# A change to a kernel

A Trainium2 kernel in raw Bass. Each change is traced through the code before it is run; then its result is given, and at the end why.

## The inputs

From the reference program:

~~~python
D_MODEL = 1024
BATCH = 1
SEQ = 512
DEPTH = 1
DEC_BATCH = 8
DEC_SEQ = 16
PAST_LEN = 256
CHUNK = 64
D_MIX = D_MODEL
D_CONV = D_MIX // 2
CONV_W = 3
N_HEADS = 8
HEAD_DIM = (D_MIX - D_CONV) // N_HEADS
N_KV_HEADS = 2
GROUP = N_HEADS // N_KV_HEADS
ROT_DIM = HEAD_DIM // 4
ROPE_THETA = 500000.0
N_IDX_HEADS = 8
IDX_DIM = 64
IDX_ROT_DIM = IDX_DIM // 4
TOP_K = 256
Q_BLOCK = 128
D_FF = 2816
EPS = 1e-6
SPLITS = (D_CONV, D_CONV, D_CONV,
          N_HEADS * HEAD_DIM, N_KV_HEADS * HEAD_DIM, N_KV_HEADS * HEAD_DIM,
          N_IDX_HEADS * IDX_DIM, IDX_DIM, N_IDX_HEADS)
D_IN = sum(SPLITS)
SPLIT_POINTS = tuple(int(s) for s in np.cumsum(SPLITS)[:-1])
kernel_name = 'hybrid_conv_dsa_macaron_stream_step'
_drawn_inputs = setup_inputs
def setup_inputs(seed: int = 0) -> dict:
    key = jax.random.key(seed)
    ks = jax.random.split(key, 24)
    f32 = jnp.float32
    nrm = lambda k, shape, s: jax.random.normal(k, shape, f32) * s
    gain = lambda k, n: 1.0 + nrm(k, (DEPTH, n), 0.02)
    return {
        'x_prompt': nrm(ks[0], (BATCH, SEQ, D_MODEL), 1.0),
        'x_sample': nrm(ks[1], (DEC_BATCH, DEC_SEQ, D_MODEL), 1.0),
        'cache_k': nrm(ks[2], (DEPTH, DEC_BATCH, PAST_LEN, N_KV_HEADS, HEAD_DIM), 1.0),
        'cache_v': nrm(ks[3], (DEPTH, DEC_BATCH, PAST_LEN, N_KV_HEADS, HEAD_DIM), 1.0),
        'cache_idx_k': nrm(ks[4], (DEPTH, DEC_BATCH, PAST_LEN, IDX_DIM), 1.0),
        'state_conv': nrm(ks[5], (DEPTH, DEC_BATCH, CONV_W - 1, D_CONV), 0.5),
        'ffn1_norm': gain(ks[6], D_MODEL),
        'ffn1_w_gate': nrm(ks[7], (DEPTH, D_MODEL, D_FF), D_MODEL ** -0.5),
        'ffn1_w_up': nrm(ks[8], (DEPTH, D_MODEL, D_FF), D_MODEL ** -0.5),
        'ffn1_w_down': nrm(ks[9], (DEPTH, D_FF, D_MODEL), D_FF ** -0.5),
        'mix_norm': gain(ks[10], D_MODEL),
        'w_in': nrm(ks[11], (DEPTH, D_MODEL, D_IN), D_MODEL ** -0.5),
        'conv_w': nrm(ks[12], (DEPTH, CONV_W, D_CONV), CONV_W ** -0.5),
        'q_norm': gain(ks[13], HEAD_DIM),
        'k_norm': gain(ks[14], HEAD_DIM),
        'idx_k_norm': gain(ks[15], IDX_DIM),
        'w_out': nrm(ks[16], (DEPTH, D_MIX, D_MODEL), D_MIX ** -0.5),
        'ffn2_norm': gain(ks[17], D_MODEL),
        'ffn2_w_gate': nrm(ks[18], (DEPTH, D_MODEL, D_FF), D_MODEL ** -0.5),
        'ffn2_w_up': nrm(ks[19], (DEPTH, D_MODEL, D_FF), D_MODEL ** -0.5),
        'ffn2_w_down': nrm(ks[20], (DEPTH, D_FF, D_MODEL), D_FF ** -0.5),
    }
def setup_inputs(seed=0):
    import zlib
    import numpy as np
    out = dict(_drawn_inputs(seed))
    spreads = {}
    factors = {'ffn1_norm': 3.549,
     'q_norm': 25.371,
     'k_norm': 8.607,
     'idx_k_norm': 3.037,
     'ffn2_norm': 8.0}
    for name, (base, spread) in spreads.items():
        noise = np.random.default_rng([zlib.crc32(name.encode()), seed]).standard_normal(out[name].shape)
        drawn = base * np.exp(spread * noise) if base else spread * noise
        out[name] = __import__('jax').numpy.asarray(drawn.astype(out[name].dtype))
    for name, factor in factors.items():
        out[name] = (out[name] * factor).astype(out[name].dtype)
    return out
~~~

## The kernel

This version passes the check below. Parts that the changes do not touch are left out, as marked.

~~~python
from contextlib import ExitStack
import numpy as np
import concourse.bass as bass
from concourse import mybir
F32 = mybir.dt.float32
F32R = mybir.dt.float32r
BF16 = mybir.dt.bfloat16
ALU = mybir.AluOpType
ACT = mybir.ActivationFunctionType
AX = mybir.AxisListType
P = 128
D = 1024
C = D // P
F = 2816
NF = F // P
SEQ, NB, NT, PAST = 512, 8, 16, 256
TOK = SEQ + NB * NT
TT = TOK // P
HALF = TOK // 2
HD = 64
# ... lines 21 to 26 left out
SD = PAST + P
TAKEN = -3.4e38
NEVER = -3.0e38
OFF = -1.0e30
# ... lines 31 to 36 stand in the diff
NJ = TT * len(TOK_N)
TOK_BANKS = (0, 1, 2, 3, 4, 5, 0, 1, 2, 3, 7, 0, 1, 2, 3)
X_PARTS = ((0, 1), (1, 2), (2, 4), (4, 6), (6, 8))
# ... lines 40 to 55 stand in the diff
        rbc = sb("rbc", [P, TOK])
        sqacc = sb("sqacc", [P, TOK])
# ... lines 58 to 75 left out
        ident_bf = bft[:, 8, :]
        gain = lambda s, c: sm[:, 8 * s + c:8 * s + c + 1]
# ... lines 78 to 91 stand in the diff
        qit_k = sb("qit_k", [P, 4 * TOK])
        q_all = sb("q_all", [P, NG * TOK])
        kt = sb("kt", [P, TOK])
        kit = sb("kit", [P, TOK])
        ikc_v = sb("ikc_v", [P, 2048])
# ... lines 97 to 104 stand in the diff
        stat = sb("stat", [P, 3 * 40])
        head_ss = sb("head_ss", [P, 55])
# ... lines 107 to 113 left out
        qt = q_all[:, 0:4 * SEQ].rearrange("p (j t) -> p j t", j=4)
        qt_s = q_all[:, 4 * SEQ:].rearrange("p (b j t) -> p j b t", b=NB, j=4)
# ... lines 116 to 122 stand in the diff
        rot = [(sqacc if n < 2 else sq)[:, 320 * (n % 2):320 * (n % 2) + 320] for n in range(4)]
        score_at = {1: 0, 2: 256, 3: 640, 4: 1152}
# ... lines 125 to 132 left out
        raw_in = [sem("raw_in0"), sem("raw_in1")]
# ... lines 134 to 137 left out
        quarter_hi = sem("quarter_hi")
        hi_ready = sem("hi_ready")
# ... lines 140 to 145 stand in the diff
        sq_added = sem("sq_added")
        colsum_done = sem("colsum_done")
# ... lines 148 to 152 left out
        glu_g_ready = sem("glu_g_ready")
        glu_free = sem("glu_free")
        tanh_ready = sem("tanh_ready")
        glu_m_ready = sem("glu_m_ready")
        hid_ready = sem("hid_ready")
        hh_ready = sem("hh_ready")
        hl_ready = sem("hl_ready")
        res_added = sem("res_added")
# ... lines 161 to 163 left out
        proj_evac = sem("proj_evac")
# ... lines 165 to 262 left out
        def wait_unit_used(eng, U):
            if U < U_TOK:
                eng.wait_ge(unit_done, U + 1)
# ... lines 266 to 269 left out
            else:
                eng.wait_ge(proj_job, NPROJ + 4 * (U - U_OUT) + 4)
# ... lines 272 to 279 left out
        def attended(buf, t):
# ... lines 281 to 286 stand in the diff
        @block.sync
        def _(sp):
            def load(U, slot, src, n, wait=True):
# ... lines 290 to 298 stand in the diff
                            load_x(sp, i + 1)
                    load(1, 1, gu[1], 2048, wait=False)
# ... lines 301 to 314 stand in the diff
                load(U, U % 2, wconv[n], 2048)
            for n, U in enumerate(range(U_OUT, U_FFN2)):
                load(U, U % 2, wout[n], 2048)
            sp.wait_ge(k_ready, 1)
            sp.wait_ge(ki_ready, 1)
            sp.wait_ge(conv_done, 4)
            sp.wait_ge(tok_evac, NJ)
            sp.dma_start(k_out, zkv[:, :, 0:128]).then_inc(kv_stored, 16)
# ... lines 323 to 329 stand in the diff
            sp.wait_ge(kv_stored, 64)
            sp.wait_ge(y_stored, 16 * C)
        @block.tensor
        def _(pe):
# ... lines 334 to 347 left out
            def column_sums(stage):
                pe.wait_ge(sq_added, (C - 1) * (stage + 1))
                for t in range(TT):
                    mm = pe.matmul(ps[:, 7, t:t + 1], sqacc[:, t * P:(t + 1) * P], ones[:, 0:1],
                                   start=True, stop=True)
                mm.then_inc(colsum_done, 1)
# ... lines 354 to 360 left out
            def glu_part(slot, m, c):
                b = 4 * slot + 2 * m
                return token_halves((b, b + 1), weight(wh, slot, 8 * m + c), weight(wl, slot, 8 * m + c),
                                    xh[:, c, :], xl[:, c, :], c == 0, c == C - 1)
            def glu_unit(slot):
                for m in range(2):
# ... lines 367 to 372 stand in the diff
                    order = [(f, j) for j in range(4) for f in range(2)]
                for f, j in order:
                    if first and f == 0:
                        pe.wait_ge(*bank_waits[j])
                    mm = token_halves((2 * j, 2 * j + 1), weight(wh, slot, 4 * f + j),
# ... lines 378 to 381 left out
                    if last and f == 1 and j < 3:
                        mm.then_inc(down_done, 1)
                mm.then_inc(unit_done, 1)
            def ffn(k):
                stage, base = 2 * k, U_FFN2 * k
                if k:
                    pe.wait_ge(lo_ready, base + 1)
                for part, (cs, m) in enumerate((cs, m) for cs in (range(0, 4), range(4, 8)) for m in range(2)):
                    if k == 0:
                        pe.wait_ge(*((part_lo, part + 1) if part < 3 else (lo_ready, 1)))
                    if k and cs[0] == 0:
                        pe.wait_ge(proj_evac, NPROJ + 2 * NOUT - 1 + m)
                    for c in cs:
# ... lines 395 to 397 left out
                        mm = glu_part(0, m, c)
                    if k and part == 2:
                        column_sums(stage)
                mm.then_inc(unit_done, 1)
                pe.wait_ge(lo_ready, base + 2)
# ... lines 403 to 408 left out
                pe.wait_ge(rbc_ready, stage + 1)
# ... lines 410 to 425 stand in the diff
                down(9, slot=1)
                down(10, last=True, slot=0)
                down(11, first=True, slot=1, bank_waits=[(res_added, C * k + j + 1) for j in range(4)])
# ... lines 429 to 436 left out
            def tok_part(g, half, t, i):
                U, J = U_TOK + 2 * g + half, TT * g + t
                c = 4 * half + i
                mm = three(ps[:, TOK_BANKS[J], 0:TOK_N[g]], xh[:, c, t * P:(t + 1) * P],
# ... lines 441 to 454 left out
            def turn_token_tile(job, pieces):
                wait_bank_free(pe, job)
                for i, piece in enumerate(pieces):
                    mm = pe.transpose(ps[:, bank(job), i * P:(i + 1) * P], piece, ident)
# ... lines 459 to 486 left out
            def proj_part(b, c):
                U = U_CONV + b // 2 if b < NPROJ else U_OUT + (b - NPROJ) // 4
# ... lines 489 to 665 left out
        def _(act):
            def copy(out, in_, scale=1.0):
                return nc.scalar.activation(out, in_, ACT.Copy, scale=scale)
            def split_hi(U, k, slot, n):
                act.wait_ge(raw_in[slot], 16 * (k + slot))
                copy(wh[:, slot, 0:n], raw[:, slot, 0:n]).then_inc(hi_ready, 1)
            def operand_hi(stage, c):
                copy(xh[:, c, :], x[:, c, :], scale=gain(stage, c)).then_inc(xh_ready, 1)
            def square(stage, c):
                if stage and c == 0:
                    act.wait_ge(bcast_done, stage)
                if c > 2:
                    act.wait_ge(sq_added, (C - 1) * stage + c - 2)
                dst = sqacc if c == 0 else (sq, sq_odd)[c % 2]
                nc.scalar.activation(dst[:, :], x[:, c, :], ACT.Square).then_inc(sq_ready, 1)
# ... lines 681 to 691 left out
            def ffn(k):
                base = U_FFN2 * k
                if k == 0:
                    act.wait_ge(small_in, 16)
                for c in range(C):
                    if k == 0:
                        act.wait_ge(x_in[x_part(c)], 16)
                    else:
                        act.wait_ge(proj_evac, NPROJ + NOUT + c + 1)
                        if c >= 4:
                            act.wait_ge(proj_job, NPROJ + 2 * NOUT)
# ... lines 703 to 707 left out
                    if k == 0 and c in (0, 1, 4, 5):
                        i = (0, 1, None, None, 2, 3)[c]
                        act.wait_ge(part_in[i], 16)
                        copy(first_part(wh, i), first_part(raw, i)).then_inc(part_hi if i < 3 else hi_ready, 1)
                if k:
                    mixer_hi(base + 1)
                else:
                    for c in range(2, 4):
                        square(0, c)
                    split_hi(1, 0, 1, 2048)
# ... lines 718 to 759 stand in the diff
            def tok_out(g, t):
                act.wait_ge(tok_job, TT * (2 * g + 1) + t + 1)
                s, p = rstd[:, t:t + 1], ps[:, TOK_BANKS[TT * g + t], :]
# ... lines 763 to 765 left out
                for a, b, dst in pieces:
                    ins = copy(dst, p[:, a:b], scale=s)
                ins.then_inc(tok_evac, 1)
            def turned_out(job, dst, n):
                wait_bank_full(act, job)
                src = ps[:, bank(job), 0:n * P]
                if len(dst.shape) == 3:
                    src = src.rearrange("p (j t) -> p j t", j=n)
                elif len(dst.shape) == 4:
                    src = src.rearrange("p (j b t) -> p j b t", j=n, b=NB)
                copy(dst, src).then_inc(bank_free[bank(job)], 1)
# ... lines 777 to 885 left out
        def _(dve):
# ... lines 887 to 891 left out
            def split_lo(n_ready, slot, n):
                dve.wait_ge(hi_ready, n_ready)
                dve.tensor_tensor(wl[:, slot, 0:n], raw[:, slot, 0:n], wh[:, slot, 0:n].bitcast(F32),
                                  ALU.subtract).then_inc(lo_ready, 1)
# ... lines 896 to 902 left out
            def operand_lo(stage, c):
                dve.wait_ge(xh_ready, C * stage + c + 1)
                dve.scalar_tensor_tensor(out=xl[:, c, :], in0=x[:, c, :], scalar=gain(stage, c),
                                         in1=xh[:, c, :].bitcast(F32), op0=ALU.mult, op1=ALU.subtract)\
                    .then_inc(xl_ready, 1)
# ... lines 908 to 919 left out
            def both(b):
                return ps[:, b:b + 2, 0:HALF]
            def halves(ap):
                return ap.rearrange("p (a b) -> p a b", a=2)
            def add_residual(c, b, scale):
                dve.scalar_tensor_tensor(out=halves(x[:, c, :]), in0=both(b), scalar=scale,
                                         in1=halves(x[:, c, :]), op0=ALU.mult, op1=ALU.add)\
                    .then_inc(res_added, 1)
            def ffn(k):
                base = U_FFN2 * k
                if k == 0:
                    for c in range(C):
                        operand_lo(0, c)
                        if c in (0, 1, 4, 5):
                            i = (0, 1, None, None, 2, 3)[c]
                            dve.wait_ge(*((part_hi, i + 1) if i < 3 else (hi_ready, 1)))
                            dve.tensor_tensor(first_part(wl, i), first_part(raw, i),
                                              first_part(wh, i).bitcast(F32), ALU.subtract)\
                                .then_inc(part_lo if i < 3 else lo_ready, 1)
                    split_lo(2, 1, 2048)
                else:
                    for c in range(4, C):
                        operand_lo(2, c)
                    mixer_lo(base + 1)
# ... lines 944 to 1002 stand in the diff
                if k == 0:
                    mixer_lo(U_TOK + 1)
            def rotate(z, n, ready):
# ... lines 1006 to 1014 left out
                ins = dve.tensor_tensor(x2, c, d, ALU.add)
                if ready is None:
                    link(ins)
                else:
                    ins.then_inc(ready, 1)
# ... lines 1020 to 1033 left out
            def add_head(t, h):
# ... lines 1035 to 1038 left out
                if h == 0:
                    ins = dve.tensor_scalar(s, r, w, None, ALU.mult)
# ... lines 1041 to 1305 left out
def tables():
# ... lines 1307 to 1313 left out
    return np.concatenate([np.eye(P, dtype=np.float32), cos, sin, same_t, spread, same_b, other], axis=1)
def bf_tables():
# ... lines 1316 to 1318 left out
    return np.concatenate([expand, np.eye(P, dtype=bool)[:, None, :]], axis=1).astype(mybir.dt.np(BF16))
def lay_out(i):
    a = {k: np.asarray(v) for k, v in i.items()}
# ... lines 1322 to 1330 stand in the diff
    tok = np.concatenate([w_in[:, 2816:2888], w_in[:, 2304:2816], w_in[:, 2048:2304], q], axis=1)
    starts = np.cumsum((0,) + TOK_N)
# ... lines 1333 to 1358 left out
OUTS = {"y_out": (P, C, TOK), "k_out": (P, TT, P), "v_out": (P, TT, P), "ik_out": (P, TT, HD),
        "conv_out": (P, 4, NB + 1, 2)}
def build(nc, arrays):
# ... lines 1362 to 1367 stand in the diff
    import concourse.bacc as bacc
# ... lines 1369 to 1381 left out
~~~

## The check

Each version is built for the chip and then run in the instruction-level simulator with its race detector on. The run must end, and the outputs must be finite and agree with the reference within bounds. A version can fail by a data race, a semaphore race, a deadlock, NaN or inf, wrong values, a read of memory that it has not written, or a refusal by the build. The simulator fills memory that was never written with NaN and refuses most reads of bytes that still belong to an earlier tile. The race detector takes semaphore waits and drains, with what follows from them, as order. Queue order serves between TensorE's matmuls and transposes, except in the row-tile case below; on another engine it does not order a compute instruction's write after an earlier compute instruction's read, whatever the distance. It also counts as data races, when nothing orders them, two engines on one PSUM bank and 32-partition quadrant, reads included; two matmuls from different row tiles of one tiling mode into one bank and quadrant; and two Pool instructions in which different Q7 cores both read or both write the same 16 partitions, the cores being counted from each operand's start partition. A wait on an engine's compute instruction covers its earlier compute instructions. Most reads of SBUF or PSUM bytes last written under another tensor's name are refused, padding included.

## Change 1, to the kernel above

~~~diff
--- before.py
+++ after.py
@@ -31,6 +31,12 @@
 MASKED = 1.0e30
 BIG = 3.0e38
 GU, DN = NF, NF
+PLAIN = 4
+PAIRS = (NF - PLAIN) // 2
+SETS = 2 * PAIRS
+TAIL = 16
+DOWN_ORDER = tuple(range(11)) + (0, 1, 4, 5, 2, 3, 6, 7, 8, 9, 10)
+Q4 = 4 * P
 UF = GU + DN
 U_TOK, U_CONV, U_OUT, U_FFN2 = UF, UF + 6, UF + 12, UF + 16
 TOK_N = (420, 420, 512)
@@ -40,16 +46,20 @@
 WARM_UP = 16
 NPROJ, NOUT = 12, 8
 def trunk(nc, xt, gu1, dn1, gu2, dn2, wtok, wconv, wout, small, gains, kcache, vcache, ikcache,
-          conv_past, tables, bf_tables, y_out, k_out, v_out, ik_out, conv_out):
+          conv_past, tables, bf_tables, x_keep, y_out, k_out, v_out, ik_out, conv_out):
     with ExitStack() as ctx:
         def sb(name, shape, dt=F32):
             return ctx.enter_context(nc.sbuf_tensor(name, shape, dt))
         def sem(name):
             return ctx.enter_context(nc.semaphore(name))
         ps = ctx.enter_context(nc.psum_tensor("ps", [P, 8, 512], F32))
+        with ExitStack() as operands_scope:
+            xr = operands_scope.enter_context(nc.sbuf_tensor("xr", [P, C, TOK], F32R))
         x = sb("x", [P, C, TOK])
-        xh = sb("xh", [P, C, TOK], F32R)
-        xl = sb("xl", [P, C, TOK], F32R)
+        with ExitStack() as operands_scope:
+            xh = operands_scope.enter_context(nc.sbuf_tensor("xh", [P, C, TOK], F32R))
+            xl = operands_scope.enter_context(nc.sbuf_tensor("xl", [P, C, TOK], F32R))
+        hid = sb("hid", [P, NF * TOK])
         raw = sb("raw", [P, 2, 2048])
         wh = sb("wh", [P, 2, 2048], F32R)
         wl = sb("wl", [P, 2, 2048], F32R)
@@ -78,14 +88,22 @@
         conv_w = lambda i, j: sm[:, 24 + 3 * i + j:25 + 3 * i + j]
         with ExitStack() as ffn_scope:
             fs = lambda name, shape, dt=F32: ffn_scope.enter_context(nc.sbuf_tensor(name, shape, dt))
-            hid = fs("hid", [P, NF * TOK])
-            glu_g = fs("glu_g", [P, TOK])
-            glu_t = fs("glu_t", [P, TOK])
+            with ExitStack() as sums_scope:
+                xd = sums_scope.enter_context(nc.sbuf_tensor("xd", [P, 5, 2, 2 * TOK], F32))
+            xs = fs("xs", [P, 5, 2, 2 * TOK], F32R)
+            sums = fs("sums", [P, 2 * Q4])
+            quart = fs("quart", [P, 4, HALF])
+            snap = fs("snap", [P, 3, HALF])
             glu_u = fs("glu_u", [P, TOK])
-            hh = fs("hh", [P, 2, 2 * TOK], F32R)
-            hl = fs("hl", [P, 2, 2 * TOK], F32R)
         sq_odd = glu_u
-        zq = sb("zq", [P, TT, 512])
+        glu_t = sqacc
+        hh, hl = xs[:, 0:2, 0, :], xs[:, 0:2, 1, :]
+        wh_flat = wh[:, :, :].rearrange("p s n -> p (s n)")
+        wl_flat = wl[:, :, :].rearrange("p s n -> p (s n)")
+        spare = hid[:, TAIL * TOK:]
+        zq = spare[:, 0:TT * 512].rearrange("p (t n) -> p t n", t=TT)
+        conv_g = spare[:, 4 * TOK:5 * TOK]
+        conv_v = spare[:, 5 * TOK:6 * TOK]
         zkv = sb("zkv", [P, TT, 256])
         zki = sb("zki", [P, TT, P])
         zwi = sb("zwi", [P, TT, 8])
@@ -97,8 +115,6 @@
         score = sb("score", [P, 256 + 384 + 512 + SD + PAD])
         mask = sb("mask", [P, 128 + 256 + 384 + 512 + SD], BF16)
         rp = sb("rp", [P, 2, 512])
-        conv_g = sb("conv_g", [P, TOK])
-        conv_v = sb("conv_v", [P, TOK])
         conv_b = sb("conv_b", [P, TOK])
         conv_u = sb("conv_u", [P, 2 + SEQ + NB * (NT + 2)])
         conv_o = sb("conv_o", [P, 4, TOK])
@@ -116,7 +132,7 @@
         kct = qit_k[:, 0:2048].rearrange("p (b s) -> p b s", b=NB)
         ikct = ikc_v[:, :].rearrange("p (b s) -> p b s", b=NB)
         vc = ikc_v[:, :].rearrange("p (b k d) -> p b k d", b=NB, k=2)
-        zq_flat = zq[:, :, :].rearrange("p t n -> p (t n)")
+        zq_flat = spare[:, 0:TT * 512]
         wt = zq_flat[:, 0:1024].rearrange("p (s n) -> p s n", s=2)
         late_rp = zq_flat[:, 1024:2048].rearrange("p (s n) -> p s n", s=2)
         att = zq_flat[:, 2048:2560]
@@ -140,6 +156,21 @@
         lo_ready = sem("lo_ready")
         unit_done = sem("unit_done")
         down_done = sem("down_done")
+        prod_done = sem("prod_done")
+        snap_ready = sem("snap_ready")
+        sum_ready = sem("sum_ready")
+        set_hi = sem("set_hi")
+        set_lo = sem("set_lo")
+        out_ready = sem("out_ready")
+        quart_tanh = sem("quart_tanh")
+        gated = sem("gated")
+        pair_hid = sem("pair_hid")
+        xn_ready = sem("xn_ready")
+        xt_ready = sem("xt_ready")
+        xo_hi = sem("xo_hi")
+        xo_lo = sem("xo_lo")
+        x_kept = sem("x_kept")
+        x_back = [sem("x_back0"), sem("x_back1")]
         xh_ready = sem("xh_ready")
         xl_ready = sem("xl_ready")
         sq_ready = sem("sq_ready")
@@ -281,6 +312,28 @@
             if t == 4:
                 return buf[:, 4:8, SEQ:TOK].rearrange("p g (b t) -> p b g t", b=NB)
             return buf[:, 4:8, t * P:(t + 1) * P]
+        def operand(i, part):
+            if i < 5:
+                return xs[:, i, part, :].rearrange("p (c t) -> p c t", c=4)
+            side = part if i == 5 else 1 - part
+            return xr[:, 4 * (i - 5):4 * (i - 4), HALF * side:HALF * (side + 1)]
+        def quadrant(i, j):
+            return x[:, 4 * i:4 * (i + 1), HALF * j:HALF * (j + 1)]
+        X_SOURCE = (quadrant(0, 0), quadrant(1, 0),
+                    *(xd[:, i, 1, :].rearrange("p (c t) -> p c t", c=4) for i in range(2, 5)),
+                    quadrant(1, 1), quadrant(1, 0))
+        RING = (0, 1, 2, 3, 4, 6, 5)
+        W_PARTS = ((0, 2), (2, 4), (6, 7), (4, 6))
+        def ring(buf, part):
+            a, b = W_PARTS[part]
+            return buf[:, Q4 * a:Q4 * b]
+        def set_source(slot, part):
+            if part == 1:
+                return sums[:, :]
+            a, b = ((0, 2), None, (1, 2), (2, 4))[part]
+            return raw[:, slot, Q4 * a:Q4 * b]
+        def pair_block(p):
+            return (TAIL + PLAIN + 2 * p) % NF
         def unit_n(U):
             return 4 * TOK_N[(U - U_TOK) // 2] if U < U_CONV else 2048
         block = ctx.enter_context(nc.Block())
@@ -290,9 +343,9 @@
                 if wait:
                     sp.wait_ge(lo_ready, U - 1)
                 sp.dma_start(raw[:, slot, 0:n], src).then_inc(raw_in[slot], 16)
-            def ffn(gu, dn, base):
-                first = 0
-                if base == 0:
+            def ffn(k, gu, dn, kept):
+                base = U_FFN2 * k
+                if k == 0:
                     for i in range(4):
                         sp.dma_start(first_part(raw, i), gu[0][:, part_cols(i)]).then_inc(part_in[i], 16)
                         if i:
@@ -301,14 +354,30 @@
                     for dst, src in ((tab[:, :], tables), (gn[:, :, :], gains), (bft[:, :, :], bf_tables),
                                      (cpast[:, :, :, :], conv_past)):
                         sp.dma_start(dst, src).then_inc(consts_in, 16)
-                    first = 1
-                with sp.Fori(first, GU // 2) as i:
+                else:
+                    for s in range(2):
+                        load(base + s, s, gu[s], 2048)
+                    for c in range(C):
+                        sp.wait_ge(proj_evac, NPROJ + NOUT + c + 1)
+                        sp.dma_start(kept[:, c, :], x[:, c, :]).then_inc(x_kept, 16)
+                with sp.Fori(1, PLAIN // 2 + 1) as i:
                     for s in range(2):
                         load(base + 2 * i + s, s, gu[2 * i + s], 2048)
-                with sp.Fori(0, DN // 2) as i:
+                sp.wait_ge(set_lo, 3 * SETS * k + 3)
+                with sp.Fori(PLAIN // 2 + 1, GU // 2) as i:
+                    for s in range(2):
+                        load(base + 2 * i + s, s, gu[2 * i + s], 2048)
+                for v in range(4):
+                    load(base + GU + v, v % 2, dn[v], 1024)
+                sp.wait_ge(unit_done, UF * k + GU)
+                for v in range(4, 12):
+                    load(base + GU + v, v % 2, dn[v], 1024)
+                    c = v - 4
+                    sp.dma_start(x[:, c, :], kept[:, c, :]).then_inc(x_back[c // 4], 16)
+                with sp.Fori(6, DN // 2) as i:
                     for s in range(2):
                         load(base + GU + 2 * i + s, s, dn[2 * i + s], 1024)
-            ffn(gu1, dn1, 0)
+            ffn(0, gu1, dn1, xt)
             for n, U in enumerate(range(U_TOK, U_CONV)):
                 load(U, U % 2, wtok[n, :, 0:unit_n(U)], unit_n(U))
             for n, U in enumerate(range(U_CONV, U_OUT)):
@@ -323,7 +392,7 @@
             sp.dma_start(v_out, zkv[:, :, 128:256]).then_inc(kv_stored, 16)
             sp.dma_start(ik_out, zki[:, :, 0:HD]).then_inc(kv_stored, 16)
             sp.dma_start(conv_out, cstate[:, :, :, :]).then_inc(kv_stored, 16)
-            ffn(gu2, dn2, U_FFN2)
+            ffn(1, gu2, dn2, x_keep)
             for c in range(C):
                 sp.wait_ge(res_added, C + c + 1)
                 sp.dma_start(y_out[:, c, :], x[:, c, :]).then_inc(y_stored, 16)
@@ -367,6 +436,54 @@
                     for c in range(C):
                         mm = glu_part(slot, m, c)
                 mm.then_inc(unit_done, 1)
+            def partial(out, ah, al, bh, bl, first, last):
+                pe.matmul(out, ah, bh, start=first, stop=False, skip_group_check=True)
+                pe.matmul(out, ah, bl, start=False, stop=False, skip_group_check=True)
+                return pe.matmul(out, al, bh, start=False, stop=last, skip_group_check=True)
+            def product(slot, i, fresh, acc, last=True):
+                out, ah, al = ps[:, 4 * slot + acc, 0:HALF], wh_flat, wl_flat
+                bh, bl, at = operand(i, 0), operand(i, 1), Q4 * RING[i]
+                for c in range(4):
+                    w = slice(at + P * c, at + P * (c + 1))
+                    mm = partial(out, ah[:, w], al[:, w], bh[:, c, :], bl[:, c, :], fresh and c == 0, last and c == 3)
+                return mm
+            def set_unit(k, p, slot, first=False):
+                g = SETS * k + 2 * p + slot
+                U = U_FFN2 * k + PLAIN + 2 * p + slot
+                pe.wait_ge(set_lo, 3 * g + 1)
+                if first:
+                    pe.wait_ge(glu_free, PLAIN * k + 3 + slot)
+                    pe.wait_ge(xo_lo, 7 * k + 1)
+                elif slot == 0:
+                    pe.wait_ge(gated, 4 * (PAIRS * k + p))
+                else:
+                    pe.wait_ge(pair_hid, 4 * (PAIRS * k + p))
+                product(slot, 0, True, 0, last=False).then_inc(prod_done, 1)
+                if first:
+                    pe.wait_ge(xo_lo, 7 * k + 2)
+                product(slot, 1, True, 1).then_inc(prod_done, 1)
+                pe.wait_ge(set_lo, 3 * g + 2)
+                pe.wait_ge(snap_ready, 3 * g + 1)
+                if first:
+                    pe.wait_ge(xo_lo, 7 * k + 3)
+                product(slot, 2, False, 0, last=False).then_inc(prod_done, 1)
+                if first:
+                    pe.wait_ge(xo_lo, 7 * k + 4)
+                product(slot, 3, True, 2, last=False).then_inc(prod_done, 1)
+                pe.wait_ge(lo_ready, U + 1)
+                pe.wait_ge(snap_ready, 3 * g + 2)
+                if first:
+                    pe.wait_ge(xo_lo, 7 * k + 5)
+                product(slot, 4, False, 0, last=False).then_inc(prod_done, 1)
+                pe.wait_ge(set_lo, 3 * g + 3)
+                pe.wait_ge(snap_ready, 3 * g + 3)
+                if first:
+                    pe.wait_ge(xo_lo, 7 * k + 6)
+                product(slot, 5, False, 2).then_inc(prod_done, 1)
+                pe.wait_ge(out_ready, 3 * g + 2)
+                if first:
+                    pe.wait_ge(xo_lo, 7 * k + 7)
+                product(slot, 6, False, 0).then_inc(unit_done, 1)
             def down_unit(slot, first, last, bank_waits=None):
                 order = [(f, j) for f in range(2) for j in range(4)]
                 if last:
@@ -410,16 +527,21 @@
                 for c in range(C):
                     mm = glu_part(1, 1, c)
                 mm.then_inc(unit_done, 1)
-                with pe.Fori(1, GU // 2) as i:
+                for s in range(2):
+                    pe.wait_ge(lo_ready, base + s + 3)
+                    pe.wait_ge(glu_free, PLAIN * k + s + 1)
+                    glu_unit(s)
+                for s in range(2):
+                    set_unit(k, 0, s, first=True)
+                with pe.Fori(1, PAIRS) as i:
                     for s in range(2):
-                        pe.wait_ge(lo_ready, base + 2 * i + s + 1)
-                        pe.wait_ge(glu_free, GU * k + 2 * i + s - 1)
-                        glu_unit(s)
+                        set_unit(k, i, s)
                 def down(v, first=False, last=False, slot=0, bank_waits=None):
                     pe.wait_ge(lo_ready, base + GU + v + 1)
                     pe.wait_ge(hl_ready, DN * k + v + 1)
                     down_unit(slot, first, last, bank_waits)
-                down(0, first=True, slot=0, bank_waits=[(glu_free, GU * (k + 1) - (j < 2)) for j in range(4)])
+                down(0, first=True, slot=0, bank_waits=[(gated, 4 * PAIRS * (k + 1)) if j < 2 else (pair_hid, 4 * PAIRS * (k + 1))
+                                                   for j in range(4)])
                 with pe.Fori(0, 4) as i:
                     down(2 * i + 1, slot=1)
                     down(2 * i + 2, slot=0)
@@ -718,42 +840,123 @@
                     for c in range(4, C):
                         square(0, c)
                 rstd_out(2 * k)
-                def glu_step(u, half, s, n):
-                    act.wait_ge(unit_done, UF * k + u + 1)
-                    split_hi(None, base // 2 + half + 1, s, n)
-                    act.wait_ge(glu_g_ready, GU * k + u + 1)
-                    nc.scalar.activation(glu_t[:, :], glu_g[:, :], ACT.Tanh, scale=0.5).then_inc(tanh_ready, 1)
-                def hidden_hi(pair, tile_pair, s):
+                first = UF * k
+                def plain_tanh(u):
+                    act.wait_ge(glu_g_ready, PLAIN * k + u + 1)
+                    nc.scalar.activation(glu_t[:, :], hid[:, (TAIL + u) * TOK:(TAIL + u + 1) * TOK], ACT.Tanh,
+                                         scale=0.5).then_inc(tanh_ready, 1)
+                def operand_out(i, sem_, count):
+                    act.wait_ge(sem_, count)
+                    copy(operand(i, 0), X_SOURCE[i]).then_inc(xo_hi, 1)
+                def set_hi_of(p, slot, part):
+                    g, h = SETS * k + 2 * p + slot, base // 2 + PLAIN // 2 + p
+                    if part == 0:
+                        act.wait_ge(raw_in[slot], 16 * (h + slot))
+                    else:
+                        act.wait_ge(sum_ready, 4 * g + (None, 3, 4, 2)[part])
+                    copy(ring(wh_flat, part), set_source(slot, part))\
+                        .then_inc(hi_ready if part == 3 else set_hi, 1)
+                def snapshot(p, slot, i):
+                    g = SETS * k + 2 * p + slot
+                    act.wait_ge(prod_done, 6 * g + (1, 3, 4)[i])
+                    if not (isinstance(g, int) and g == 0):
+                        act.wait_ge(out_ready, 3 * g - (2, 0, 1)[i])
+                    copy(snap[:, i, :], ps[:, 4 * slot + (0, 0, 2)[i], 0:HALF]).then_inc(snap_ready, 1)
+                def quarter_tanh(p, i, block):
+                    if i < 3:
+                        act.wait_ge(out_ready, 3 * (SETS * k + 2 * p) + i + 1)
+                        src = hid[:, bass.ds(block * TOK + (0, TOK + HALF, HALF)[i], HALF)]
+                    else:
+                        act.wait_ge(unit_done, first + PLAIN + 2 * p + 1)
+                        src = ps[:, 0, 0:HALF]
+                    nc.scalar.activation(quart[:, i, :], src, ACT.Tanh, scale=0.5).then_inc(quart_tanh, 1)
+                def period(p, slot, block, ahead=True, early=False):
+                    g = SETS * k + 2 * p + slot
+                    gate = slot == 0
+                    np_, ns = (p, 1) if gate else (p + 1, 0)
+                    if not early:
+                        snapshot(p, slot, 0)
+                    if ahead:
+                        act.wait_ge(prod_done, 6 * g + 2)
+                        set_hi_of(np_, ns, 0)
+                    else:
+                        hidden_hi(0, 0)
+                        act.wait_ge(prod_done, 6 * g + 2)
+                        split_hi(None, (base + GU) // 2, 0, 1024)
+                    if gate:
+                        quarter_tanh(p, 0, block)
+                    if not early:
+                        snapshot(p, slot, 1)
+                        snapshot(p, slot, 2)
+                    if ahead:
+                        act.wait_ge(prod_done, 6 * g + 4)
+                        set_hi_of(np_, ns, 1)
+                    else:
+                        hidden_hi(1, 1)
+                    if gate:
+                        quarter_tanh(p, 1, block)
+                    if ahead:
+                        act.wait_ge(prod_done, 6 * g + 6)
+                        set_hi_of(np_, ns, 2)
+                    if gate:
+                        quarter_tanh(p, 2, block)
+                        quarter_tanh(p, 3, block)
+                    act.wait_ge(unit_done, first + PLAIN + 2 * p + slot + 1)
+                    if ahead:
+                        set_hi_of(np_, ns, 3)
+                    else:
+                        split_hi(None, (base + GU) // 2 + 1, 1, 1024)
+                def hidden_hi(tile_pair, s):
                     copy(hh[:, s, :], hid[:, bass.ds(tile_pair * 2 * TOK, 2 * TOK)]).then_inc(hh_ready, 1)
-                with act.Fori(0, GU // 2 - 1) as i:
+                act.wait_ge(unit_done, first + 1)
+                split_hi(None, base // 2 + 1, 0, 2048)
+                plain_tanh(0)
+                act.wait_ge(unit_done, first + 2)
+                split_hi(None, base // 2 + 1, 1, 2048)
+                plain_tanh(1)
+                operand_out(0, xn_ready, C * k + 4)
+                operand_out(1, xn_ready, C * (k + 1))
+                act.wait_ge(unit_done, first + 3)
+                set_hi_of(0, 0, 0)
+                set_hi_of(0, 0, 1)
+                operand_out(2, xt_ready, 4 * k + 2)
+                plain_tanh(2)
+                operand_out(3, xt_ready, 4 * k + 1)
+                operand_out(4, xt_ready, 4 * k + 4)
+                snapshot(0, 0, 0)
+                act.wait_ge(unit_done, first + 4)
+                set_hi_of(0, 0, 3)
+                set_hi_of(0, 0, 2)
+                operand_out(5, xt_ready, 4 * k + 4)
+                snapshot(0, 0, 1)
+                act.wait_ge(xo_lo, 7 * k + 6)
+                operand_out(6, xt_ready, 4 * k + 3)
+                snapshot(0, 0, 2)
+                plain_tanh(3)
+                period(0, 0, pair_block(0), early=True)
+                period(0, 1, pair_block(0))
+                with act.Fori(1, PAIRS - 1) as i:
                     for s in range(2):
-                        glu_step(2 * i + s, i, s, 2048)
-                act.wait_ge(hid_ready, GU * k + 2)
-                for s in range(2):
-                    glu_step(GU - 2 + s, GU // 2 - 1, s, 1024)
-                    act.wait_ge(hid_ready, GU * k + 2 * s + 2)
-                    hidden_hi(s, s, s)
+                        period(i, s, 2 * (i - 1))
+                period(PAIRS - 1, 0, pair_block(PAIRS - 1))
+                period(PAIRS - 1, 1, pair_block(PAIRS - 1), ahead=False)
                 def down_step(v, half, s, tile_pair):
-                    act.wait_ge(unit_done, UF * k + GU + v + 1)
+                    act.wait_ge(unit_done, first + GU + v + 1)
                     split_hi(None, (base + GU) // 2 + half + 1, s, 1024)
-                    hidden_hi(None, tile_pair, s)
+                    hidden_hi(tile_pair, s)
+                act.wait_ge(pair_hid, 4 * PAIRS * (k + 1))
                 with act.Fori(0, 4) as i:
                     for s in range(2):
                         down_step(2 * i + s, i, s, 2 * i + s + 2)
-                act.wait_ge(hid_ready, GU * (k + 1))
-                down_step(8, 4, 0, 10)
-                down_step(9, 4, 1, 0)
-                down_step(10, 5, 0, 1)
-                if k == 0:
-                    for c in range(4):
-                        act.wait_ge(res_added, c + 1)
-                        operand_hi(1, c)
-                    for c in range(4):
-                        square(1, c)
-                down_step(11, 5, 1, 2)
-                with act.Fori(0, 4) as i:
-                    for s in range(2):
-                        down_step(2 * i + 12 + s, i + 6, s, 2 * i + s + 3)
+                for v in range(8, DN - 2):
+                    down_step(v, v // 2, v % 2, DOWN_ORDER[v + 2])
+                    if k == 0 and v == 12:
+                        act.wait_ge(hl_ready, v + 3)
+                        for c in range(4):
+                            act.wait_ge(res_added, c + 1)
+                            operand_hi(1, c)
+                        for c in range(4):
+                            square(1, c)
                 if k == 0:
                     mixer_hi(U_TOK)
                     mixer_hi(U_TOK + 1)
@@ -944,59 +1147,195 @@
                 mean_squares(2 * k)
                 diagonals(2 * k)
                 dve.wait_ge(rbc_ready, 2 * k + 1)
-                def glu_step(u, s, n, first=False):
-                    e = GU * k + u
-                    if not first:
+                first = UF * k
+                def plain_out(u, s):
+                    e = PLAIN * k + u
+                    if e:
                         dve.wait_ge(hid_ready, e)
-                    dve.wait_ge(unit_done, UF * k + u + 1)
-                    dve.tensor_tensor(halves(glu_g[:, :]), both(4 * s), halves(rbc[:, :]), ALU.mult)\
-                        .then_inc(glu_g_ready, 1)
+                    dve.wait_ge(unit_done, first + u + 1)
+                    dve.tensor_tensor(halves(hid[:, (TAIL + u) * TOK:(TAIL + u + 1) * TOK]), both(4 * s),
+                                      halves(rbc[:, :]), ALU.mult).then_inc(glu_g_ready, 1)
                     dve.tensor_tensor(halves(glu_u[:, :]), both(4 * s + 2), halves(rbc[:, :]), ALU.mult)\
                         .then_inc(glu_free, 1)
-                    split_lo(base + u + 3, s, n)
+                def plain_hid(u):
+                    e, h = PLAIN * k + u, hid[:, (TAIL + u) * TOK:(TAIL + u + 1) * TOK]
                     dve.wait_ge(tanh_ready, e + 1)
-                    dve.scalar_tensor_tensor(out=glu_g[:, :], in0=glu_t[:, :], scalar=1.0, in1=glu_g[:, :],
+                    dve.scalar_tensor_tensor(out=h, in0=glu_t[:, :], scalar=1.0, in1=h,
                                              op0=ALU.add, op1=ALU.mult).then_inc(glu_m_ready, 1)
                     dve.wait_ge(glu_free, e + 1)
                     dve.wait_ge(glu_m_ready, e + 1)
-                    dve.tensor_tensor(hid[:, bass.ds(u * TOK, TOK)], glu_g[:, :], glu_u[:, :], ALU.mult)\
-                        .then_inc(hid_ready, 1)
+                    dve.tensor_tensor(h, h, glu_u[:, :], ALU.mult).then_inc(hid_ready, 1)
+                def normalised(c):
+                    dve.scalar_tensor_tensor(out=x[:, c, :], in0=x[:, c, :], scalar=gain(2 * k, c), in1=rbc[:, :],
+                                             op0=ALU.mult, op1=ALU.mult).then_inc(xn_ready, 1)
+                def operand_rest(i):
+                    dve.wait_ge(xo_hi, 7 * k + i + 1)
+                    dve.tensor_tensor(operand(i, 1), X_SOURCE[i], operand(i, 0).bitcast(F32), ALU.subtract)\
+                        .then_inc(xo_lo, 1)
+                def token_sum(out, a, b):
+                    dve.tensor_tensor(out, a, b, ALU.subtract).then_inc(xt_ready, 1)
+                def weight_sum(p, slot, i):
+                    g, h = SETS * k + 2 * p + slot, base // 2 + PLAIN // 2 + p
+                    a = [raw[:, slot, Q4 * n:Q4 * (n + 1)] for n in range(4)]
+                    s2, s1 = sums[:, 0:Q4], sums[:, Q4:2 * Q4]
+                    if i == 0:
+                        dve.wait_ge(raw_in[slot], 16 * (h + slot))
+                        if not (isinstance(g, int) and g == 0):
+                            dve.wait_ge(set_lo, 3 * g - 1)
+                        ins = dve.tensor_tensor(s1, a[2], a[3], ALU.add)
+                    elif i == 1:
+                        dve.wait_ge(sum_ready, 4 * g + 1)
+                        ins = dve.tensor_tensor(a[2], a[0], a[2], ALU.subtract)
+                    elif i == 2:
+                        ins = dve.tensor_tensor(s2, s1, a[0], ALU.subtract)
+                    else:
+                        dve.wait_ge(set_lo, 3 * g + 1)
+                        dve.wait_ge(sum_ready, 4 * g + 3)
+                        ins = dve.tensor_tensor(a[1], a[1], s2, ALU.subtract)
+                    ins.then_inc(sum_ready, 1)
+                def set_rest(p, slot, part):
+                    g = SETS * k + 2 * p + slot
+                    if part == 3:
+                        dve.wait_ge(hi_ready, base + PLAIN + 2 * p + slot + 1)
+                    else:
+                        dve.wait_ge(set_hi, 3 * g + part + 1)
+                    dve.tensor_tensor(ring(wl_flat, part), set_source(slot, part),
+                                      ring(wh_flat, part).bitcast(F32), ALU.subtract)\
+                        .then_inc(lo_ready if part == 3 else set_lo, 1)
+                def hid_at(block, i):
+                    return hid[:, bass.ds(block * TOK + (0, TOK + HALF, HALF, TOK)[i], HALF)]
+                def out_of(p, slot, i, block):
+                    g = SETS * k + 2 * p + slot
+                    dve.wait_ge(prod_done, 6 * g + (2, 5, 6)[i])
+                    dve.wait_ge(snap_ready, 3 * g + (1, 3, 2)[i])
+                    if slot:
+                        dve.wait_ge(gated, 4 * (PAIRS * k + p) + i + 1)
+                    dve.tensor_tensor(quart[:, i, :] if slot else hid_at(block, i),
+                                      ps[:, 4 * slot + (1, 0, 2)[i], 0:HALF], snap[:, (0, 2, 1)[i], :], ALU.add)\
+                        .then_inc(out_ready, 1)
+                def gate_or_mul(p, slot, i, block):
+                    g, h = SETS * k + 2 * p + slot, hid_at(block, i)
+                    fourth = ps[:, 4 * slot, 0:HALF]
+                    if i == 3:
+                        dve.wait_ge(unit_done, first + PLAIN + 2 * p + slot + 1)
+                    else:
+                        dve.wait_ge(out_ready, 3 * g + i + 1)
+                    if slot == 0:
+                        dve.wait_ge(quart_tanh, 4 * (PAIRS * k + p) + i + 1)
+                        dve.scalar_tensor_tensor(out=h, in0=quart[:, i, :], scalar=1.0,
+                                                 in1=fourth if i == 3 else h, op0=ALU.add, op1=ALU.mult)\
+                            .then_inc(gated, 1)
+                    else:
+                        dve.wait_ge(gated, 4 * (PAIRS * k + p) + i + 1)
+                        dve.tensor_tensor(h, fourth if i == 3 else quart[:, i, :], h, ALU.mult)\
+                            .then_inc(pair_hid, 1)
+                def period(p, slot, block, ahead=True, early=False):
+                    np_, ns = (p, 1) if slot == 0 else (p + 1, 0)
+                    if ahead and not early:
+                        weight_sum(np_, ns, 0)
+                    out_of(p, slot, 0, block)
+                    if early:
+                        out_of(p, slot, 1, block)
+                        weight_sum(np_, ns, 0)
+                    if ahead:
+                        set_rest(np_, ns, 0)
+                        weight_sum(np_, ns, 1)
+                        weight_sum(np_, ns, 2)
+                    else:
+                        hidden_lo(0, 0, 0)
+                        split_lo(base + GU + 1, 0, 1024)
+                    gate_or_mul(p, slot, 0, block)
+                    if ahead:
+                        set_rest(np_, ns, 1)
+                        weight_sum(np_, ns, 3)
+                    else:
+                        hidden_lo(1, 1, 1)
+                    if not early:
+                        out_of(p, slot, 1, block)
+                    out_of(p, slot, 2, block)
+                    gate_or_mul(p, slot, 1, block)
+                    if ahead:
+                        set_rest(np_, ns, 2)
+                    if early:
+                        plain_hid(3)
+                    gate_or_mul(p, slot, 2, block)
+                    gate_or_mul(p, slot, 3, block)
+                    if ahead:
+                        set_rest(np_, ns, 3)
+                    else:
+                        split_lo(base + GU + 2, 1, 1024)
                 def hidden_lo(pair, tile_pair, s):
                     dve.wait_ge(hh_ready, DN * k + pair + 1)
                     dve.tensor_tensor(hl[:, s, :], hid[:, bass.ds(tile_pair * 2 * TOK, 2 * TOK)],
                                       hh[:, s, :].bitcast(F32), ALU.subtract).then_inc(hl_ready, 1)
-                glu_step(0, 0, 2048, first=(k == 0))
-                glu_step(1, 1, 2048)
-                with dve.Fori(1, GU // 2 - 1) as i:
+                plain_out(0, 0)
+                split_lo(base + 3, 0, 2048)
+                plain_hid(0)
+                if k:
+                    dve.wait_ge(x_kept, 16 * C)
+                for c in range(4):
+                    normalised(c)
+                plain_out(1, 1)
+                split_lo(base + 4, 1, 2048)
+                plain_hid(1)
+                operand_rest(0)
+                for c in range(4, C):
+                    normalised(c)
+                for i in range(3):
+                    weight_sum(0, 0, i)
+                operand_rest(1)
+                token_sum(X_SOURCE[3], quadrant(0, 1), quadrant(0, 0))
+                dve.wait_ge(xt_ready, 4 * k + 1)
+                dve.wait_ge(xn_ready, C * (k + 1))
+                token_sum(X_SOURCE[2], quadrant(1, 1), X_SOURCE[3])
+                dve.wait_ge(xt_ready, 4 * k + 2)
+                dve.wait_ge(xo_lo, 7 * k + 2)
+                token_sum(quadrant(1, 0), quadrant(1, 0), X_SOURCE[2])
+                plain_out(2, 0)
+                set_rest(0, 0, 0)
+                set_rest(0, 0, 1)
+                dve.wait_ge(xt_ready, 4 * k + 3)
+                operand_rest(2)
+                plain_hid(2)
+                operand_rest(3)
+                token_sum(X_SOURCE[4], quadrant(1, 1), quadrant(0, 1))
+                weight_sum(0, 0, 3)
+                dve.wait_ge(xt_ready, 4 * (k + 1))
+                operand_rest(4)
+                plain_out(3, 1)
+                set_rest(0, 0, 3)
+                set_rest(0, 0, 2)
+                operand_rest(5)
+                operand_rest(6)
+                period(0, 0, pair_block(0), early=True)
+                period(0, 1, pair_block(0))
+                with dve.Fori(1, PAIRS - 1) as i:
                     for s in range(2):
-                        glu_step(2 * i + s, s, 2048)
-                for s in range(2):
-                    glu_step(GU - 2 + s, s, 1024)
-                    hidden_lo(s, s, s)
+                        period(i, s, 2 * (i - 1))
+                period(PAIRS - 1, 0, pair_block(PAIRS - 1))
+                period(PAIRS - 1, 1, pair_block(PAIRS - 1), ahead=False)
                 def down_step(v, s, tile_pair):
                     split_lo(base + GU + v + 3, s, 1024)
                     hidden_lo(v + 2, tile_pair, s)
                 def add_half(half):
+                    dve.wait_ge(x_back[half], 64 * (k + 1))
                     for j in range(4):
                         if j < 3:
                             dve.wait_ge(down_done, 3 * (2 * k + half) + j + 1)
                         else:
-                            dve.wait_ge(unit_done, UF * k + GU + DN // 2 * (half + 1))
+                            dve.wait_ge(unit_done, first + GU + DN // 2 * (half + 1))
                         add_residual(4 * half + j, 2 * j, 0.25)
+                dve.wait_ge(pair_hid, 4 * PAIRS * (k + 1))
                 with dve.Fori(0, 4) as i:
                     for s in range(2):
                         down_step(2 * i + s, s, 2 * i + s + 2)
-                down_step(8, 0, 10)
-                down_step(9, 1, 0)
-                add_half(0)
-                down_step(10, 0, 1)
-                if k == 0:
-                    for c in range(4):
-                        operand_lo(1, c)
-                down_step(11, 1, 2)
-                with dve.Fori(0, 4) as i:
-                    for s in range(2):
-                        down_step(2 * i + 12 + s, s, 2 * i + s + 3)
+                for v in range(8, DN - 2):
+                    if v == 10:
+                        add_half(0)
+                    down_step(v, v % 2, DOWN_ORDER[v + 2])
+                    if k == 0 and v == 12:
+                        for c in range(4):
+                            operand_lo(1, c)
                 if k == 0:
                     mixer_lo(U_TOK)
                 add_half(1)
@@ -1322,9 +1661,13 @@
     x_all = np.concatenate([a["x_prompt"].reshape(SEQ, D), a["x_sample"].reshape(NB * NT, D)])
     def gate_up(g, u):
         both = np.stack([g[0], u[0]]).reshape(2, C, P, NF, P)
-        return both.transpose(3, 2, 0, 1, 4).reshape(NF, P, 2 * C * P)
+        plain = both[:, :, :, :PLAIN].transpose(3, 2, 0, 1, 4).reshape(PLAIN, P, 2 * C * P)
+        sets = both[:, :, :, PLAIN:].reshape(2, C, P, PAIRS, 2, P)
+        return np.concatenate([plain, sets.transpose(3, 0, 2, 4, 1, 5).reshape(SETS, P, 2 * C * P)])
     def down(w):
-        return w[0].reshape(NF // 2, 2, P, 2, 4, P).transpose(3, 0, 2, 1, 4, 5).reshape(DN, P, 8 * P)
+        blocks = w[0].reshape(NF, P, 2, 4, P)[[(b - TAIL) % NF for b in range(NF)]]
+        units = blocks.reshape(NF // 2, 2, P, 2, 4, P).transpose(3, 0, 2, 1, 4, 5)
+        return np.concatenate([units[0], units[1][list(DOWN_ORDER[11:])]]).reshape(DN, P, 8 * P)
     w_in = a["w_in"][0]
     gb, gc, xv = (w_in[:, 512 * n:512 * (n + 1)] for n in range(3))
     q = w_in[:, 1536:2048].reshape(D, 2, NG, HD).transpose(0, 2, 1, 3).reshape(D, 512)
@@ -1362,6 +1705,7 @@
     args = {n: nc.dram_tensor(n, v.shape, mybir.dt.from_np(v.dtype), kind="ExternalInput").ap()
             for n, v in arrays.items()}
     args |= {n: nc.dram_tensor(n, s, F32, kind="ExternalOutput").ap() for n, s in OUTS.items()}
+    args["x_keep"] = nc.dram_tensor("x_keep", (P, C, TOK), F32, kind="Internal").ap()
     trunk(nc, **args)
     return nc
 def kernel(**inputs):
~~~

### Trace

1. Hunks in order.
 - Constants: `PLAIN` 4, `PAIRS` 9, `SETS` 18, `TAIL` 16, `DOWN_ORDER`, `Q4` 512.
 - Buffers: `xr` takes the bytes of `x`; `hid` takes those of `xh` and `xl`; `xd`/`xs` share bytes; `sums`, `quart`, `snap` are new; `glu_t` becomes `sqacc`; `zq`, `conv_g`, `conv_v` move into `hid`'s tail.
 - Semaphores: fifteen names are added, among them `set_hi`, `set_lo`, `x_kept`, `x_back`.
 - Helpers: `operand`, `quadrant`, `ring`, `pair_block`.
 - SP: new load order, a store of x to `kept`, and its reload.
 - PE: `product` and `set_unit` on banks 0-2 and 4-6.
 - ACT and DVE: `period`, plain units, `DOWN_ORDER`.
 - Host: weight layouts and the DRAM tensor `x_keep`.

2. Space. TOK = 512 + 128 = 640, so one block is 2560 bytes. The permanent part was x, xh, xl 61440; it is now x 20480 plus hid 56320 = 76800, up 15360. The ffn scope was 56320 + 7680 + 20480 = 84480. It is now xs 51200 + sums 4096 + quart 5120 + snap 3840 + glu_u 2560 = 66816. Permanent plus ffn falls by 2304. The mixer side loses zq 10240 and conv_g/conv_v 5120, exactly the growth. The space closes.

3. Is the seven-product algebra right? Host columns of a set are (block 0, c 0-3), (block 0, c 4-7), (block 1, c 0-3), (block 1, c 4-7): A11, A12, A21, A22. `weight_sum` forms s1 = A21+A22, a2 = A11-A21, s2 = s1-A11, a1 = A12-s2. The token sums give T1 = B12-B11, T2 = B22-T1, B21-T2 and B22-B12. Bank 0 gathers P0, P0+P2, +P4, +P6; bank 2 gathers P3, then P5. The outputs P0+P1, P0+P2+P4+P3, P0+P2+P3+P5 and P0+P2+P4+P6 are C11, C22, C12, C21. `hid_at` offsets 0, TOK+HALF, HALF, TOK agree.

4. Do writes into the shared weight ring overtake PE? Part 0 (quarters 0, 1) waits `6 * g + 2`, part 1 (2, 3) waits `6 * g + 4`, and part 2 (6) waits `6 * g + 6`, by when product 5 has read ring 6. Part 3 (4, 5) waits the set's `unit_done`. Each follows its last reader. For the first set, `unit_done` first+3 frees the slot 0 half and first+4 the slot 1 half.

5. x and xr share bytes. `operand_out(5)` overwrites quadrant (0,0) after `xt_ready` 4k+4, which covers the last token sum. `operand_rest(5)` waits `xo_hi` 7k+6, so its write over quadrant (0,1) follows those reads. `operand_out(6)` waits `xo_lo` 7k+6 before writing over quadrant (1,1). The reload into `x` comes after `unit_done` UF*k+GU, when PE has finished with `xr`.

6. hid against xh/xl. Plain units write blocks 16-19; pair 0 writes 20, 21; pair 1 writes 0, 1; pair 8 writes 14, 15. xh and xl are last read by unit 3, before those. At v = 12 ACT waits `hl_ready` 15; pairs 0, 1, 4, 5 of the second half are then split, so xh 0-3 (blocks 0-3) and xl 0-3 (blocks 8-11) are free.

7. zkv lies under `xs[:, 0, 0, :]` in the second ffn, and SP's only printed `kv_stored` wait stands at its end, after that ffn. The old hid blocks 4 and 5 covered zkv too, and the removed glu loops held no such wait. Any wait sits in omitted lines, so its placement is not guessed at.

8. Run `raw_in` by hand for k = 0. `split_hi` waits `act.wait_ge(raw_in[slot], 16 * (k + slot))`. Unit 0 arrives through `part_in`. Slot 0 counts units 2, 4, ...; slot 1 counts units 1, 3, ....
 - Unit 2: `base//2 + 1`, slot 0: 16, one load. Agrees.
 - Unit 3: 1 + 1 = 2 loads, units 1 and 3. Agrees.
 - Set unit 5: h = 2, slot 1: 3 loads (1, 3, 5). Agrees.
 - Last set unit 21: h = 10, plus 1 = 11 loads. Agrees.
 - Down unit 22: `split_hi(None, (base + GU) // 2, 0, 1024)`: 11 loads, units 2..22. Agrees.
 - Down unit 23: `split_hi(None, (base + GU) // 2 + 1, 1, 1024)`: 11 + 1 + 1 = 13, a wait for 208. Slot 1 loads through unit 23 number 12, or 192.

9. Is unit 23's figure a convention, or one too many? The removed `glu_step` for u = 21 used half 10, giving `base // 2 + 11` plus slot 1 = 12, a wait for 192. `down_step(1, 0, 1, 3)` passes 11 + 0 + 1 and waits 208 for unit 25, which truly is the thirteenth load. So the new call for unit 23 asks for unit 25's arrival.

10. Can unit 25 be loaded by then? SP runs `load(base + GU + v, v % 2, dn[v], 1024)`, and for v = 3 waits `lo_ready >= U - 1` = 24. The `lo_ready` increments are unit 0, unit 1, plain 2 and 3 (4 in all), 18 sets (22), down unit 22 (23), down unit 23 (24). The twenty-fourth is DVE's `split_lo(base + GU + 2, 1, 1024)`, which waits `hi_ready` 24. That `hi_ready` comes from the copy ACT is holding. No other printed DMA increments `raw_in[1]`: part loads use `part_in`, reloads use `x_back`.

11. The cycle: ACT waits for `raw_in[1]` 208; SP cannot issue unit 25 until `lo_ready` 24; DVE cannot raise it until `hi_ready` 24; ACT raises that only after its wait. Each queue runs its waits in order, so nothing later helps. PE stalls too: down(1) needs `lo_ready` 24.

12. Is an earlier stall present? SP after unit 5 waits `set_lo` 3; its producers need only units 0-4, all loaded. First-set products wait on `xo_lo` 1..7, and ACT/DVE reach those with early `snapshot` and `out_of` calls matched to `prod_done`. The last period's hi copy for unit 22 needs 11 loads, which are issued. Execution reaches the last pair of the first ffn.

13. Weighing: the stall in steps 8-11 is certain on every schedule, in the first ffn. The possible hazard of step 7 lies in the second ffn, which would never be reached. Forecast: the kernel should deadlock at the split of the second down unit, ACT waiting for a load that itself waits on that split.

Verdict before the run: it deadlocks (chance of passing: 3 in 100).

### Result

The version deadlocked.

~~~text
DeadlockException: Deadlock detected!
simulate(): machine quiescent with 7 timeline(s) still parked — deadlock:
  Core 0: DVE waits for ACT, ACT waits for SP, SP waits for DVE.
  The program has branches, so an instruction said to be still to come may never run.
  Core 0: DVE is stuck at I-7056 (TensorTensor, kernel.py:1097): hi_ready (Sem118) is 23 and must be >= 24. ACT I-5594 (Activation, kernel.py:790) would add 1, but ACT is stuck at it; 56 more instructions would add to it.
  Core 0: ACT is stuck at I-5594 (Activation, kernel.py:790): raw_in1 (Sem109) is 192 and must be >= 208. SP I-122 (DMACopy, kernel.py:345) would add 16, but SP is stuck at it; 23 more instructions would add to it.
  Core 0: SP is stuck at I-122 (DMACopy, kernel.py:345): lo_ready (Sem119) is 23 and must be >= 24. DVE I-7056 (TensorTensor, kernel.py:1097) would add 1, but DVE is stuck at it; 56 more instructions would add to it.
  Core 0: PL is stuck at I-8527 (EventSemaphore, just before kernel.py:1594): sq_ready (Sem140) is 8 and must be >= 10. ACT I-5675 (Activation, kernel.py:802) would add 1, but comes 35 instructions after I-5594, where ACT is stuck; 15 more instructions would add to it.
  Core 0: PE is stuck at I-1290 (RegisterAlu, just before kernel.py:411): lo_ready (Sem119) is 23 and must be >= 24. DVE I-7056 (TensorTensor, kernel.py:1097) would add 1, but DVE is stuck at it; 56 more instructions would add to it.
~~~

## Trying a fix

Steps 8 to 11 found it. ACT waits for raw_in1 208 where unit 23 is load 12, or 192; SP and DVE both stand at lo_ready and hi_ready 23 of 24. The call must pass `(base + GU) // 2`, since `split_hi` adds the slot itself.

~~~diff
--- before.py
+++ after.py
@@ -906,5 +906,5 @@
                         set_hi_of(np_, ns, 3)
                     else:
-                        split_hi(None, (base + GU) // 2 + 1, 1, 1024)
+                        split_hi(None, (base + GU) // 2, 1, 1024)
                 def hidden_hi(tile_pair, s):
                     copy(hh[:, s, :], hid[:, bass.ds(tile_pair * 2 * TOK, 2 * TOK)]).then_inc(hh_ready, 1)
~~~

The wait becomes 16 * (11 + 1) = 192, already reached; in the second ffn it becomes 16 * 42 = 672, the load of unit 83. The calls in `down_step` count correctly and stay. No space or order changes. The remaining risk is a fault that the deadlock hid: the new overlays in the mixer and second ffn, such as `zkv` under `xs`, depend on left-out waits. The other printed counts agree, so passing is more likely than not. Chance of passing: 66 in 100.

The patched version passed the check.

The run confirms that the waits for 192 and 672 suffice and that the mixer and second ffn bring no fault that the check sees; it does not test the chip, where the patched version was not run. The patch cures the fault: the copy still waits for unit 23's data. It gives up no overlap and no part of the change, and the printed `down_step` calls need no mending.

## Why change 1 failed

The deciding rule is the code's arithmetic: a wait must not need a load that itself waits on the waiter's own later work. Before the change the last `glu_step` passed half 10 and added one, which asked for exactly unit 23. The cycle consists of real semaphore waits, so a chip would hang as well (not run). The Trainium skill's page "Debugging Trainium Hangs" lists unsatisfiable semaphore waits as a cause.

The trace in hindsight. The trace's forecast was right, and steps 8 to 11 decided it. Step 7 rested on left-out lines: whether the second ffn's writes over `zkv` follow the stores. The failing run never got there, so its result does not settle it; the patched version keeps those lines and passed the check, which settles it for the simulator only. Step 12's view that the earlier part runs through is confirmed by the counts reached.

To carry over. When a copy is moved to a new place in a two-slot load pipeline, recompute its wait from the helper's own formula, slot term included, count the loads of that slot, and check that the load demanded does not itself wait on the copy's result.
